# A change to a kernel

A Trainium2 kernel in Tile. Each change is traced through the code before it is run; then its result is given, and at the end why.

## The inputs

From the reference program:

~~~python
D_MODEL = 1024
BATCH = 1
SEQ = 512
DEPTH = 2
N_META = 16
MLA_HEADS = 8
Q_LORA = 384
KV_LORA = 256
QK_NOPE = 64
QK_ROPE = 32
V_HEAD = 64
ROPE_THETA = 10000.0
Q_BLOCK = 128
HG_HEADS = 4
HG_KDIM = 128
HG_VDIM = 128
HG_CHUNK = 64
D_FF = 2816
EPS = 1e-6
NEG_BIG = -1e30
F_MIN = 1e-20
MLA_WIDTH = MLA_HEADS * V_HEAD
HG_FWIDTH = HG_HEADS * HG_KDIM
HG_WIDTH = HG_HEADS * HG_VDIM
IN_SPLITS = (Q_LORA, KV_LORA, QK_ROPE, HG_FWIDTH, HG_FWIDTH, HG_WIDTH, HG_WIDTH, D_MODEL, D_MODEL)
D_IN = sum(IN_SPLITS)
DEPTH_2 = 1
SSM_WIDTH = D_MODEL // 2
SSM_GROUP = 16
SSM_GROUPS = SSM_WIDTH // SSM_GROUP
SSM_STATE = 64
N_HEADS = 8
HEAD_DIM = 64
ATTN_WIDTH = N_HEADS * HEAD_DIM
KV_DIM = HEAD_DIM
IDX_HEADS = 4
IDX_DIM = 64
INDEX_TOPK = 256
N_BRANCH = 2
D_FF_2 = -(-8 * D_MODEL // (3 * 256)) * 256
RMS_EPS = 1e-6
DT_MIN = 1e-3
DT_MAX = 1e-1
IN_SIZES = (SSM_WIDTH, ATTN_WIDTH, KV_DIM, KV_DIM, IDX_HEADS * IDX_DIM, IDX_DIM, IDX_HEADS, N_BRANCH * D_MODEL)
def setup_inputs(seed=0):
    out = dict(first_inputs(seed))
    for name, value in second_inputs(seed + 1).items():
        if name != "x":
            out[name + "_2"] = value
    return out
def setup_inputs(seed=0):
    import zlib
    import numpy as np
    out = dict(_drawn_inputs(seed))
    spreads = {}
    factors = {'ffn1_norm': 3.308,
     'mix_norm': 3.058,
     'q_norm': 8.0,
     'kv_norm': 8.0,
     'hg_lb_raw': 2.827,
     'hg_norm': 4.759,
     'ffn2_norm': 3.972,
     'norm1_g_2': 4.723,
     'A_re_2': 64.0,
     'A_im_2': 36.392,
     'log_dt_2': 36.976,
     'B_re_2': 51.296,
     'B_im_2': 51.168,
     'C_re_2': 51.352,
     'C_im_2': 51.816,
     'b_glu_2': 44.317,
     'q_norm_g_2': 8.0,
     'k_norm_g_2': 8.0,
     'idx_k_norm_g_2': 7.672,
     'norm2_g_2': 3.569}
    for name, (base, spread) in spreads.items():
        noise = np.random.default_rng([zlib.crc32(name.encode()), seed]).standard_normal(out[name].shape)
        drawn = base * np.exp(spread * noise) if base else spread * noise
        out[name] = __import__('jax').numpy.asarray(drawn.astype(out[name].dtype))
    for name, factor in factors.items():
        out[name] = (out[name] * factor).astype(out[name].dtype)
    return out
~~~

## The kernel

This version passes the check below. Parts that the changes do not touch are left out, as marked.

~~~python
import math
import numpy as np
import concourse.bass as bass
import concourse.tile as tile
from concourse import mybir
F32 = mybir.dt.float32
F32R = mybir.dt.float32r
U8 = mybir.dt.uint8
AF = mybir.ActivationFunctionType
OP = mybir.AluOpType
PSUM = bass.MemoryType.PSUM
D = 1024
KT = D // 128
SEQ = 512
META = 16
L = SEQ + META
DEPTH = 2
MLA_HEADS = 8
HG_HEADS = 4
# ... lines 20 to 119 left out
def pack(a):
    out = {}
    xt = a["x"][0].T.reshape(KT, 128, SEQ).transpose(1, 0, 2)
    mt = a["meta_tokens"].T.reshape(KT, 128, META).transpose(1, 0, 2)
# ... lines 124 to 129 left out
    def gain(n, l):
        if n in pairs:
            return np.concatenate([a[k][l] for k in pairs[n]])
        return a[n] if l is None else a[n][l]
    out["gains"] = np.concatenate([gain(n, l).reshape(-1, 128).T for n, l in GAINS], axis=1)
# ... lines 135 to 145 left out
def constants():
    c = {}
    pos = np.concatenate([META + np.arange(SEQ), np.arange(META)]).astype(np.float32)
# ... lines 149 to 151 left out
    c["rope"] = np.concatenate([np.ones((64, L), np.float32), cos, cos, -sin, sin], axis=0)
    i = np.arange(128)
    tri = np.where(i[None, :] <= i[:, None], 0.0, NEG).astype(np.float32)
    c["mask"] = np.concatenate([np.zeros((128, 384), np.float32), tri, np.zeros((128, META), np.float32)], axis=1)
# ... lines 156 to 159 left out
    reset = np.ones((128, L), np.float32)
    reset[:, ::128] = 0.0
    c["reset"] = reset
    row = np.concatenate([np.arange(8)[::-1], 1 + np.arange(8), np.arange(8), np.arange(64), np.arange(64) > 0])
    c["steps"] = np.broadcast_to(row.astype(np.float32), (128, len(row)))
# ... lines 165 to 170 stand in the diff
        self.cost, self.fn, self.chunks = cost, fn, tuple(chunks)
def weave(*lists):
    totals = [max(sum(i.cost for i in x), 1e-9) for x in lists]
    at, done, out = [0] * len(lists), [0.0] * len(lists), []
    while True:
        live = [n for n in range(len(lists)) if at[n] < len(lists[n])]
# ... lines 177 to 183 left out
class Kernel:
    N_SLOT = 74
    H = 4
# ... lines 187 to 193 stand in the diff
        self.small = ctx.enter_context(tc.tile_pool(name="small", bufs=4))
        self.dram = ctx.enter_context(tc.tile_pool(name="dram", bufs=1, space=bass.MemoryType.DRAM))
        psum = ctx.enter_context(tc.tile_pool(name="psum", bufs=1, space=PSUM))
        self.psum = psum
        self.free_slots = list(range(self.N_SLOT))
        self.peak = 0
        self.uid = 0
        self.prog = []
    def bank(self):
        self.uid += 1
        return self.psum.tile([128, 512], F32, tag="bank", bufs=8, name=f"bank_{self.uid}")
    def alloc(self, name, dt=F32, n=L):
# ... lines 206 to 219 left out
    def run(self):
# ... lines 221 to 224 left out
        def dma(i):
            idx, nk, m, _ = CHUNKS[order[i]]
            t = self.wp.tile([128, 1024], F32, tag=f"raw{i % self.RAW}", name=f"raw_{i}")
            self.nc.sync.dma_start(t[:, :nk * m], self.ins["w"][idx, :, :nk * m])
            raws[i] = t
        def split(i):
            _, nk, m, _ = CHUNKS[order[i]]
            n = nk * m
# ... lines 233 to 239 stand in the diff
                                       lo[:, :n].rearrange("p (k m) -> p k m", k=nk))
        def ahead(top):
# ... lines 242 to 262 left out
    def mm3(self, ps, w, x, k, wk, cols, start, stop, m=128):
        hi, lo = w
        xh, xl = x
        mm = self.nc.tensor.matmul
        for p, (c0, c1) in zip(ps, cols):
            mm(p, hi[:, wk, :m], xh[k][:, c0:c1], start=start, stop=False)
            mm(p, hi[:, wk, :m], xl[k][:, c0:c1], start=False, stop=False)
            mm(p, lo[:, wk, :m], xh[k][:, c0:c1], start=False, stop=stop)
    def accum(self, n):
        cols = [(0, 264), (264, 528)] if n == L else [(0, n)]
        return [self.bank()[:, :c1 - c0] for c0, c1 in cols], cols
    def fl(self, x):
        return x.bitcast(F32)
    def split_x(self, src, n, name, scale=None, lo="gpsimd"):
# ... lines 277 to 290 stand in the diff
    def rms_factor(self, srcs, n, width, name, over=None):
        nc = self.nc
        over = self.ones if over is None else over
        r = self.alloc(name)
        v = self.alloc("var")
        segs = [(0, 264), (264, 528)] if n == L else [(0, n)]
        for c0, c1 in segs:
# ... lines 298 to 312 stand in the diff
        nc.vector.tensor_tensor(r[:, :n], r[:, :n], v[:, :n], op=OP.mult)
    def prep(self, m, n, gname, l, st):
        nc = self.nc
        h = self.h[m]
        xh, xl = self.split_x(h, n, "x", scale=self.gain(gname, l, m))
# ... lines 318 to 324 stand in the diff
            nc.vector.tensor_tensor(st["sum"][:, :n], st["sum"][:, :n], sq[:, :n], op=OP.add)
            self.free(sq)
# ... lines 327 to 331 left out
    def ffn(self, tag, n, st, alpha, nxt):
# ... lines 333 to 336 left out
                nc.vector.tensor_tensor(t[:, a:b], p, st["R"][:, a:b], op=OP.mult)
        def evac_gate(pg, cols):
# ... lines 339 to 352 stand in the diff
        def gu(j):
# ... lines 354 to 411 left out
    def dense(self, name, n, evac, st, nk=KT, k0=0, m=128, x=None, done=None, chunk=True):
# ... lines 413 to 415 left out
        for i, (a, b) in enumerate(segs):
            at = {}
            for ka in range(0, nk, step):
                def fn(a=a, b=b, at=at, ks=range(ka, min(ka + step, nk)), last=i == len(segs) - 1):
# ... lines 420 to 422 left out
                    xx = x() if x else (st["xh"], st["xl"])
                    for k in ks:
                        self.mm3([at["ps"]], w, xx, k, k0 + k, [(a, b)], k == 0, k == nk - 1, m)
                    if ks[-1] == nk - 1:
                        if not x:
                            self.prep_end(L, st)
                        evac(at["ps"], a, b)
                        if last and done:
# ... lines 431 to 433 left out
    def times_r(self, S, st, key, rows=128, steps=None):
        def evac(bk, a, b):
            if key not in S:
                S[key] = self.alloc(key.replace(".", "_"))
            if steps:
                self.nc.vector.tensor_tensor(S[key][:, :b].rearrange("p (j c) -> p c j", j=steps),
                                             bk.rearrange("p (c j) -> p c j", j=steps),
                                             st["R"][:, :b].rearrange("p (c j) -> p c j", j=steps), op=OP.mult)
            else:
                self.nc.vector.tensor_tensor(S[key][:rows, a:b], bk, st["R"][:rows, a:b], op=OP.mult)
        return evac
    def attention(self, units, geom, q, k, bias, sc, values, put):
        nc = self.nc
        U = {}
        def s_pass(u):
            h, qt = units[u]
            c0, n, nb, meta = geom(qt)
            qa, ka = q(h)[:, c0:c0 + n], k(h)
            wr = 128 * nb
            w = wr + META * meta
# ... lines 454 to 456 left out
            if meta:
                pm = ps[:n, wr:w] if w <= 512 else self.bank()[:n, :META]
                nc.tensor.matmul(pm, qa, ka[:, SEQ:L], start=True, stop=True)
            p = self.alloc("p")
            nm = self.small.tile([128, 1], F32, name="nm")
            sm = self.small.tile([128, 1], F32, name="sm")
            w0 = min(w, 512)
            nc.vector.tensor_tensor_reduce(p[:n, :w0], ps[:n, :w0], bias(qt)[:, :w0], -sc, 3e38, OP.add, OP.min, nm[:n])
# ... lines 465 to 471 stand in the diff
        def t_pass(u):
            h, qt = units[u]
            c0, n, nb, meta = geom(qt)
# ... lines 475 to 480 left out
            if meta:
                pm = ps[:META, 128 * nb:128 * nb + n] if nb < 4 else self.bank()[:META, :n]
                nc.tensor.transpose(pm, p[:n, 128 * nb:128 * nb + META], self.ident[:n, :n])
            def cp(d, s):
# ... lines 485 to 491 stand in the diff
                cp(ptm[:, :n], pm)
            self.free(p)
            U[u] = (pt, ptm, ri)
        def o_pass(u):
            h, qt = units[u]
            c0, n, nb, meta = geom(qt)
            pt, ptm, ri = U.pop(u)
            bk = self.bank()[:n, :64]
            for b in range(nb):
                nc.tensor.matmul(bk, pt[:, 128 * b:128 * b + n], values(b, h), start=b == 0, stop=b == nb - 1 and not meta)
            if meta:
                nc.tensor.matmul(bk, ptm[:, :n], values(4, h), start=nb == 0, stop=True)
            nc.vector.tensor_scalar(put(h, qt)[:n, 64 * (h % 2):64 * (h % 2) + 64], bk, ri[:n], None, op0=OP.mult)
            if pt is not None:
# ... lines 506 to 508 left out
        def width(u):
            _, _, nb, meta = geom(units[u][1])
            return 128 * nb + META * meta
        for t in range(n + 2):
            if t < n:
                items.append(Item(0.0017 * width(t) + 0.1, lambda t=t: s_pass(t)))
            if 0 <= t - 1 < n:
                items.append(Item(0.00085 * width(t - 1) + 0.1, lambda t=t: t_pass(t - 1)))
            if 0 <= t - 2:
                items.append(Item(0.00088 * width(t - 2) + 0.1, lambda t=t: o_pass(t - 2)))
        return items
    def meta_tile(self, name):
        return self.small.tile([META, 128], F32, name=name, bufs=2)
    def o_turn(self, o, om, n):
        nc = self.nc
        ot = self.alloc("ot")
# ... lines 525 to 535 stand in the diff
        for m in range(KT):
# ... lines 537 to 540 left out
    def merge(self, tag, n, S, st, nxt):
        nc = self.nc
        M = ([], [])
        c3 = 0.22 * 3
# ... lines 545 to 551 stand in the diff
                if i < KT:
# ... lines 553 to 593 left out
    def split_y(self, S, key, src, n):
        S[key] = ([], [])
        for j in range(4):
            t = S.pop((src, j))
# ... lines 598 to 601 left out
    def mixer(self, l, st, nxt):
        nc = self.nc
        nq = L if l == 0 else SEQ
        qts = ([4] if l == 0 else []) + [0, 1, 2, 3]
        S = {}
        def dense(name, n, evac, **kw):
            return self.dense(name, n, evac, st, **kw)
        def times_r(key):
            return self.times_r(S, st, key)
        def low_rank(name, count, gname, n, width):
            items = []
# ... lines 613 to 619 stand in the diff
                sqs = [S.pop(f"{name}sq.{m}") for m in range(count)]
                r = self.rms_factor(sqs, n, width, "r" + name)
                self.free(*sqs)
                hs, ls = [], []
                for m in range(count):
                    c = S.pop(f"{name}.{m}")
                    nc.vector.scalar_tensor_tensor(c[:, :n], c[:, :n], self.gain(gname, l, m), r[:, :n],
# ... lines 627 to 634 left out
        def kpe_evac(bk, a, b):
# ... lines 636 to 639 left out
            nc.vector.tensor_tensor(kt[64:128, a:b], bk[64:128], st["R"][64:128, a:b], op=OP.mult)
# ... lines 641 to 645 left out
        def values():
            hs, ls = S["ckv"]
            hi, lo = self.split_of[f"v{l}"]
            vs = []
            for b in range(5):
                c0, nt = (128 * b, 128) if b < 4 else (SEQ, META)
                bk = self.bank()[:nt, :512]
                for k in range(2):
# ... lines 654 to 660 stand in the diff
            items = []
            name = f"qk{l}.{j}"
            def q_evac(h):
                def evac(bk, a, b):
# ... lines 665 to 668 left out
                    nc.vector.tensor_tensor(q[0:96, a:b], bk[0:96], self.rope[0:96, a:b], op=OP.mult)
                    nc.vector.tensor_tensor(t[64:96, a:b], bk[96:128], self.rope[96:128, a:b], op=OP.mult)
                    nc.gpsimd.tensor_tensor(q[64:96, a:b], q[64:96, a:b], t[64:96, a:b], op=OP.add)
                return evac
            def k_evac(bk, a, b):
                for i in range(2):
                    h = 2 * j + i
# ... lines 676 to 682 stand in the diff
                             done=lambda h=h: self.free(S.pop(("qt", h))))
                items += part
            items += dense(name, L, k_evac, chunk=False, nk=2, k0=6, x=lambda: S["ckv"])
            return items
        def att_items(j):
            def geom(qt):
                return (128 * qt, 128, qt + 1, True) if qt < 4 else (SEQ, META, 0, True)
            def bias(qt):
                return self.mask[:, 384 - 128 * qt:L] if qt < 4 else self.mask[:META, 384:384 + META]
            def values(b, h):
                return S["v"][b][:128 if b < 4 else META, 64 * h:64 * h + 64]
# ... lines 694 to 698 left out
            def finish():
                o, om = S.pop(("o", j))
                S["ot", j] = self.o_turn(o, om, nq)
# ... lines 702 to 705 left out
            items = self.attention(units, geom, lambda h: S["q", h][0:96], lambda h: S["k", h][0:96], bias, 96 ** -0.5,
                                   values, put)
            return items + [Item(0.6, finish)]
        def hg_dense(j):
            items = []
            for n, w in (("f", L), ("i", L), ("q", nq), ("g", nq)):
                items += dense(f"h{n}{l}.{j}", w, times_r(f"z{n}.{j}"))
            return items
        def hg_items(j):
            X = {}
# ... lines 716 to 734 stand in the diff
                self.free(t, t2, t3)
                X.update(q=zq, b=zf, g=zg, k=k)
            def trans(src, key, real):
                t = self.alloc(key, n=SEQ)
                self.uid += 1
                tm = self.small.tile([META, 128], F32, name=key + "m", bufs=2)
# ... lines 741 to 750 stand in the diff
                trans(z, "vt", 4)
                self.free(z)
            def state_in():
                b, k = X["b"], X["k"]
                e = self.alloc("kh")
                b3 = b[:, :384].rearrange("p (c t) -> p c t", c=3)
# ... lines 757 to 770 stand in the diff
                trans(X["kh"], "kt", 3)
                self.free(X.pop("kh"))
            def states():
# ... lines 774 to 780 left out
                s = self.alloc("st", n=SEQ)
                nc.vector.tensor_copy(s[:, :128], bk7[:, 384:512])
                for c in range(3):
                    nc.vector.scalar_tensor_tensor(s[:, 128 * c + 128:128 * c + 256], s[:, 128 * c:128 * c + 128], X["eb"][:, c:c + 1],
# ... lines 785 to 787 left out
                a = self.alloc("A", n=SEQ)
                nc.gpsimd.memset(a[:, :SEQ], 0.0)
                X["a"] = a
                if l == 0:
                    am = self.small.tile([META, META], F32, name="am")
                    nc.gpsimd.memset(am, 0.0)
                    X["am"] = am
            def el(i):
                h = LEVELS[i]
                n = L if l == 0 and h <= 8 else SEQ
                b, q, k = X["b"], X["q"], X["k"]
                d = self.alloc("X")
                def view(t):
# ... lines 801 to 808 stand in the diff
            def take(i, lhs, rhs):
# ... lines 810 to 824 left out
                if h == 64:
                    nc.vector.tensor_copy(a[:64, :SEQ].rearrange("p (c t) -> p c t", c=4)[:, :, 64:],
                                          ps[:64, :256].rearrange("p (c t) -> p c t", c=4))
                elif h:
                    nc.vector.copy_predicated(a[:, :SEQ].rearrange("p (c s two h) -> p c s two h", c=4, two=2, h=h)[:, :, :, 1, :],
                                              second(self.lmask[:, i, :])[:, None].to_broadcast([128, 4, two, h]),
                                              ps[:, :256].rearrange("p (c s h) -> p c s h", c=4, h=h))
                else:
                    nc.vector.copy_predicated(a[:, :SEQ].rearrange("p (c t) -> p c t", c=4),
                                              self.lmask[:, i:i + 1, :].to_broadcast([128, 4, 128]),
                                              ps.rearrange("p (c t) -> p c t", c=4))
                if meta:
                    m = META // 2 if h else META
                    pm = (ps[:META, 256:256 + m] if h else self.bank()[:META, :m])
                    nc.tensor.matmul(pm, lhs[:, SEQ:L], second(rhs[:, SEQ:L]), start=True, stop=True)
                    if h:
                        pm = pm.rearrange("p (s h) -> p s h", h=h)
                    nc.vector.copy_predicated(second(X["am"][:, :]), second(self.lmask[:META, i, :META]), pm)
# ... lines 843 to 850 left out
            def out():
                a, s, qh = X.pop("a"), X.pop("s"), X.pop("qh")
                vt, vm = X.pop("vt")
                bk7 = self.bank()
                for c in range(4):
                    sl = slice(128 * c, 128 * c + 128)
                    nc.tensor.matmul(bk7[:, sl], vt[:, sl], a[:, sl], start=True, stop=False)
                    nc.tensor.matmul(bk7[:, sl], s[:, sl], qh[:, sl], start=False, stop=True)
                o = self.alloc("ho")
                nc.vector.tensor_copy(o[:, :SEQ], bk7[:, :SEQ])
                if l == 0:
                    pm = self.bank()
                    nc.tensor.matmul(pm[:, :META], vm, X.pop("am"), start=True, stop=True)
# ... lines 864 to 870 stand in the diff
            def norm():
                sq, o = X.pop("sq"), X.pop("o")
                r = self.rms_factor([sq], nq, 128, "ro")
                nc.vector.scalar_tensor_tensor(o[:, :nq], o[:, :nq], self.gain("hg_norm", l, 0), r[:, :nq], op0=OP.mult, op1=OP.mult)
                self.free(sq, r)
# ... lines 876 to 883 left out
        ckv, ckv_norm = low_rank("ckv", 2, "kv_norm", L, 256)
        cq, cq_norm = low_rank("cq", 3, "q_norm", nq, 384)
        d0 = hg_dense(0)
        h1, h2 = len(d0) // 4, len(d0) // 2
        self.prog += ckv + dense(f"kpe{l}", L, kpe_evac, done=kpe_done) + [ckv_norm] + cq + d0[:h1] + [cq_norm] + d0[h1:h2]
        self.add(7.0, values, [f"v{l}"])
        self.prog += qk_items(0) + d0[h2:]
        gates = self.gate_items(str(l), nq, S, st)
        for j in range(4):
# ... lines 893 to 900 left out
            if j == 3:
                cut = len(gates) - len(gates) // 4
                self.prog += weave(att_items(j) + [Item(0.0, lambda: self.free(*S.pop("v")))], hg_items(j), gates[:cut])
                self.prog += [Item(0.0, lambda: (self.split_y(S, "ya", "ot", nq), self.split_y(S, "yb", "y", nq)))] + gates[cut:]
            else:
                self.prog += weave(att_items(j), hg_items(j), nextd)
        self.merge(str(l), nq, S, st, nxt)
    def reduce_angle(self, t, w):
# ... lines 909 to 912 left out
            nc.vector.scalar_tensor_tensor(t, w, -c, t, op0=OP.mult, op1=OP.add)
# ... lines 914 to 922 stand in the diff
        for name, shape in (("win", [128, 2, 16, 128]), ("wo", [128, 2, 16, 128]), ("k", [16, 32, 240]),
                            ("rot", [128, 3, 16, 64]), ("u", [SEQ, SEQ]), ("y", [SEQ, SEQ])):
            dr[name] = self.dram.tile(shape, F32, name="s5_" + name)
        X = {}
# ... lines 927 to 929 left out
        def params():
            self.half_pi = self.cst.tile([128, 1], F32, name="half_pi")
            nc.gpsimd.memset(self.half_pi, math.pi / 2)
            pa = X["pa"] = self.alloc("s5a")
            nc.sync.dma_start(pa[:, :48].rearrange("p (a i) -> p a i", a=3), self.ins["s5a"])
            X["pb"] = [self.alloc("s5b"), self.alloc("s5b")]
            for i in range(2):
                nc.sync.dma_start(X["pb"][i][:, :512].rearrange("p (a i q) -> p a i q", a=2, q=16), self.ins["s5b"][:, 2 * i:2 * i + 2])
            steps = X["steps"] = self.alloc("steps")
            nc.sync.dma_start(steps[:, :152], self.ins["steps"])
            dd = X["dd"] = self.alloc("s5d")
            nc.sync.dma_start(dd[:16, :32], self.ins["s5d"])
# ... lines 942 to 945 left out
        def small():
# ... lines 947 to 957 stand in the diff
            tt(sn, sn, mag, mul)
# ... lines 959 to 971 left out
            X.update(x=xx, th=th, cr=cr, ci=ci, w16=w, mag8=t1, t0=t0)
# ... lines 973 to 999 left out
        def magnitudes():
            steps, t = X["steps"], X["t"]
            pr, pi = X["pt"]
            def v(a):
# ... lines 1004 to 1016 stand in the diff
            def v(t):
# ... lines 1018 to 1022 left out
        def rotation_out(hf):
# ... lines 1024 to 1029 left out
            tt(v(w), X["mag8"][:, sl, None].to_broadcast([128, 8, 64]), steps[:, None, 88:152].to_broadcast([128, 8, 64]), mul)
# ... lines 1031 to 1051 left out
        def w_in_turn(qr, ri):
            t = X.pop("wi")
# ... lines 1054 to 1060 stand in the diff
            t = cmul(qr, 8, X["pb"][1], 2 * ri)
            nc.sync.dma_start(dr["wo"][:, ri, 4 * qr:4 * qr + 4, :], t[:, :512].rearrange("p (i n) -> p i n", i=4))
# ... lines 1063 to 1081 left out
                w = self.small.tile([16, 4, 16], F32, name="dsk", bufs=2)
# ... lines 1083 to 1098 left out
    def prep_2(self, m, st):
        nc = self.nc
        n = SEQ
# ... lines 1102 to 1115 stand in the diff
        if m < KT - 1:
            return
        rf = self.rms_factor([st["sum", 0]], n, D, "rf")
        ps = self.accum(n)[0][0]
# ... lines 1120 to 1129 left out
    def block_2(self, st, nxt):
        nc = self.nc
        n = SEQ
        S = {}
# ... lines 1134 to 1137 left out
                nc.gpsimd.tensor_tensor(h[:, :n], h[:, :n], st["rf"][:, :n], op=mul)
            self.free(st.pop("rf"))
# ... lines 1140 to 1161 stand in the diff
        def score(qt, h):
            w = 128 * (qt + 1)
            row = slice(64 * (h % 2), 64 * (h % 2) + 64)
            ki = S["kk" if h % 2 == 0 else "kk_"]
# ... lines 1166 to 1172 stand in the diff
            prev = self.mask[:, 384 - 128 * qt:512] if h == 0 else acc[:, :w]
            wi = S["vt"][:, 68 * qt + 64 + h:68 * qt + 65 + h]
            nc.vector.scalar_tensor_tensor(acc[:, :w], rel[:, :w], wi, prev, op0=mul, op1=add)
            self.free(rel)
        def top(qt, first, last):
            acc = S["sc", qt][:, :128 * (qt + 1)]
            for i in range(first, last):
# ... lines 1180 to 1182 left out
            if last == TOPK // 8:
                nc.vector.tensor_scalar(acc, acc, TAKEN, NEG, op0=OP.not_equal, op1=mul)
        def bias(qt):
            return S["sc", qt][:, :128 * (qt + 1)] if qt else self.mask[:, 384:512]
# ... lines 1187 to 1191 left out
        def att(qt):
            def q(h):
                return S[f"q.{h // 2}"][64 * (h % 2):64 * (h % 2) + 64]
            def k(h):
                return S["kk" if h % 2 else "kk_"][64 * (h % 2):64 * (h % 2) + 64]
            return self.attention([(h, qt) for h in range(8)], lambda qt: (128 * qt, 128, qt + 1, False), q, k, bias, 64 ** -0.5,
                                  lambda b, h: S["vt"][:, 68 * b:68 * b + 64], put)
        def finish():
            for j in range(4):
                o = S.pop(("o", j))
                S["ot", j] = self.o_turn(o, None, n)
                self.free(o)
            self.free(S.pop("kk"), S.pop("kk_"), S.pop("vt"), *[S.pop(f"qi.{m}") for m in range(2)],
                      *[S.pop(f"q.{m}") for m in range(4)], *[S.pop(("sc", qt)) for qt in (1, 2, 3)])
            self.split_y(S, "yb", "ot", n)
        def u_out(m):
# ... lines 1208 to 1211 left out
            src = dr["u"].rearrange("(g q) (j c) -> j q g c", q=16, j=8)
            for j in range(8):
                nc.sync.dma_start(t[16 * j:16 * j + 16, :n].rearrange("q (g c) -> q g c", g=8), src[j, :, 8 * m:8 * m + 8])
        def load(key, src, parts):
            t = S[key] = self.alloc("s5")
            v = t[:, :n].rearrange("p (i c) -> p i c", i=parts)
            nc.sync.dma_start(v, src)
# ... lines 1219 to 1290 left out
            nc.sync.dma_start(y[:, :n], dr["y"][128 * q:128 * q + 128])
        def gelu():
# ... lines 1293 to 1299 stand in the diff
                hs.append(hh)
                ls.append(ll)
                self.free(y)
            S["ygs"] = (hs, ls)
            S["ya"] = ([], [])
# ... lines 1305 to 1311 stand in the diff
                S["ya"][1].append(ll)
                self.free(z)
# ... lines 1314 to 1329 left out
        P += proj("kk2", "kk") + proj("qi2.0", "qi.0") + [item(kk_norm)] + proj("qi2.1", "qi.1") + proj("vw2", "vw", 68)
# ... lines 1331 to 1353 left out
    def setup(self, more):
        nc = self.nc
        self.consts_now()
        def const(name, shape, dt=F32, src=None):
            t = self.cst.tile(shape, dt, name=name)
            nc.sync.dma_start(t, self.ins[src or name])
# ... lines 1360 to 1362 left out
        for k in range(KT):
            t = self.alloc(f"h{k}")
            nc.sync.dma_start(t, self.ins["x"][:, k, :])
# ... lines 1366 to 1369 left out
    def setup_late(self):
        nc = self.nc
        def const(name, shape, dt=F32):
            t = self.cst.tile(shape, dt, name=name)
            nc.sync.dma_start(t, self.ins[name])
            return t
        self.mask = const("mask", [128, L])
        self.rope, self.reset = self.alloc("rope"), self.alloc("reset")
        nc.sync.dma_start(self.rope, self.ins["rope"])
        nc.sync.dma_start(self.reset, self.ins["reset"])
# ... lines 1380 to 1382 left out
        for i in range(2):
            t = self.alloc("lm")
            v = t[:, :512].rearrange("p (i c) -> p i c", i=4)
            nc.sync.dma_start(v, self.ins["lmask"][:, 4 * i:4 * i + 4])
            nc.vector.tensor_copy(self.lmask[:, 4 * i:4 * i + 4], v)
            self.free(t)
    def lower_bounds(self):
        nc = self.nc
        raw = self.lbr
        sm = self.cst.tile([128, 4, HG_HEADS], F32, name="lbw")
        mx, e0, e1 = sm[:, 0], sm[:, 1], sm[:, 2]
# ... lines 1394 to 1400 stand in the diff
        nc.vector.tensor_tensor(sm[:, 3], e0, e1, op=OP.add)
        self.lb1 = self.cst.tile([128, HG_HEADS], F32, name="lb1")
        self.olb = self.cst.tile([128, HG_HEADS], F32, name="olb")
        nc.vector.tensor_tensor(self.lb1, sm[:, 3], e0, op=OP.subtract)
        nc.vector.tensor_scalar(self.olb, self.lb1, -1.0, 1.0, op0=OP.mult, op1=OP.add)
    def consts_now(self):
# ... lines 1407 to 1409 left out
        self.eps = self.cst.tile([128, 1], F32, name="eps")
        nc.gpsimd.memset(self.eps, EPS)
    def build(self):
# ... lines 1413 to 1418 left out
        st, nxt = begin("ffn1_norm", 0, L)
# ... lines 1420 to 1424 left out
        for l in range(DEPTH):
            n2 = L if l == 0 else SEQ
            st_m, nxt_m = begin("mix_norm", l, L)
            at = len(self.prog)
            self.ffn(f"a{l}", L, st, 0.5, nxt_m)
# ... lines 1430 to 1436 left out
            if l == 0:
                st, nxt = begin("ffn1_norm", 1, L)
# ... lines 1439 to 1443 left out
        st_c, nxt_c = begin("norm2_g_2", 0, SEQ)
        self.block_2(st_2, nxt_c)
        self.ffn("c", SEQ, st_c, 1.0, self.store)
    def store(self, m):
        self.nc.sync.dma_start(self.out[:, m, :], self.h[m][:, :SEQ])
def kernel(**inputs):
# ... lines 1450 to 1454 left out
    ins = {k: nc.dram_tensor(f"in_{k}_dram", v.shape, mybir.dt.from_np(v.dtype), kind="ExternalInput").ap()
# ... lines 1456 to 1464 left out
~~~

## The check

Each version is built for the chip and then run in the instruction-level simulator with its race detector on. The run must end, and the outputs must be finite and agree with the reference within bounds. A version can fail by a data race, a semaphore race, a deadlock, NaN or inf, wrong values, a read of memory that it has not written, or a refusal by the build. The simulator fills memory that was never written with NaN and refuses most reads of bytes that still belong to an earlier tile. Tile gives a tile its slot at its first write; tiles of one tag take their slots in the order in which the code first writes them, while other ready work may be reordered; a deadlock over slots is found when the kernel is built. The race detector takes semaphore waits and drains, with what follows from them, as order. Queue order serves between TensorE's matmuls and transposes, except in the row-tile case below; on another engine it does not order a compute instruction's write after an earlier compute instruction's read, whatever the distance. It also counts as data races, when nothing orders them, two engines on one PSUM bank and 32-partition quadrant, reads included; two matmuls from different row tiles of one tiling mode into one bank and quadrant; and two Pool instructions in which different Q7 cores both read or both write the same 16 partitions, the cores being counted from each operand's start partition. A wait on an engine's compute instruction covers its earlier compute instructions. Most reads of SBUF or PSUM bytes last written under another tensor's name are refused, padding included.

## Change 1, to the kernel above

~~~diff
--- before.py
+++ after.py
@@ -165,6 +165,22 @@
     half = np.arange(128) // 64
     c["halves"] = (half[:, None] == half[None, :]).astype(np.float32)
     return c
+PLAIN = (AF.Copy, AF.Identity, AF.Square, AF.Relu, AF.Abs)
+class Scalar:
+    def __init__(self, tc):
+        self.tc, self.e, self.last = tc, tc.nc.scalar, None
+    def chain(self, i):
+        i = i.ins
+        if self.last is not None:
+            self.tc.add_manual_dep(i, self.last.name, mybir.DependencyInfo(mybir.DependencyClass.NoSync, mybir.DependencyReason.DATA),
+                                   reason="tables")
+        self.last = i
+    def activation(self, out, in_, func, **kw):
+        i = self.e.activation(out, in_, func, **kw)
+        if func not in PLAIN:
+            self.chain(i)
+    def preload_act_table_set(self, name):
+        self.chain(self.e.preload_act_table_set(name))
 class Item:
     __slots__ = ("cost", "chunks", "fn")
     def __init__(self, cost, fn, chunks=()):
@@ -187,7 +203,7 @@
     RAW = 3
     def __init__(self, ctx, tc, ins, out):
         self.tc, self.nc, self.ins, self.out = tc, tc.nc, ins, out
-        ctx.enter_context(tc.manual_schedule(engines={mybir.EngineType.Activation}))
+        self.sc = Scalar(tc)
         self.slots = ctx.enter_context(tc.tile_pool(name="slots", bufs=1))
         self.cst = ctx.enter_context(tc.tile_pool(name="cst", bufs=1))
         self.wp = ctx.enter_context(tc.tile_pool(name="wp", bufs=1))
@@ -233,7 +249,7 @@
             t = raws.pop(i)
             hi = self.wp.tile([128, 1024], F32R, tag=f"hi{i % self.H}", name=f"whi_{i}")
             lo = self.wp.tile([128, 1024], F32R, tag=f"lo{i % self.H}", name=f"wlo_{i}")
-            self.nc.scalar.activation(hi[:, :n], t[:, :n], AF.Copy)
+            self.sc.activation(hi[:, :n], t[:, :n], AF.Copy)
             e = self.nc.vector if i % 3 == 0 else self.nc.gpsimd
             e.tensor_tensor(lo[:, :n], t[:, :n], hi[:, :n].bitcast(F32), op=OP.subtract)
             self.split_of[order[i]] = (hi[:, :n].rearrange("p (k m) -> p k m", k=nk),
@@ -277,14 +293,14 @@
         nc = self.nc
         h, l = self.alloc(name + "h", F32R), self.alloc(name + "l", F32R)
         if scale is None:
-            nc.scalar.activation(h[:, :n], src[:, :n], AF.Copy)
+            self.sc.activation(h[:, :n], src[:, :n], AF.Copy)
             getattr(nc, lo).tensor_tensor(l[:, :n], src[:, :n], self.fl(h[:, :n]), op=OP.subtract)
         else:
-            nc.scalar.activation(h[:, :n], src[:, :n], AF.Copy, scale=scale)
+            self.sc.activation(h[:, :n], src[:, :n], AF.Copy, scale=scale)
             nc.vector.scalar_tensor_tensor(l[:, :n], src[:, :n], scale, self.fl(h[:, :n]), op0=OP.mult, op1=OP.subtract)
         return h, l
     def ln_exp(self):
-        self.nc.scalar.preload_act_table_set("natural_log_exp_and_others")
+        self.sc.preload_act_table_set("natural_log_exp_and_others")
     def gain(self, name, l, k):
         o, _ = GAINS[name, l]
         return self.gains[:, o + k:o + k + 1]
@@ -298,15 +314,15 @@
             p = self.bank()[:, :c1 - c0]
             for j, s in enumerate(srcs):
                 nc.tensor.matmul(p, over, s[:, c0:c1], start=j == 0, stop=j == len(srcs) - 1)
-            nc.scalar.activation(v[:, c0:c1], p, AF.Identity, scale=1.0 / width, bias=self.eps)
+            self.sc.activation(v[:, c0:c1], p, AF.Identity, scale=1.0 / width, bias=self.eps)
         self.rsqrt(r, v, n)
         self.free(v)
         return r
     def rsqrt(self, r, v, n):
         nc = self.nc
         self.ln_exp()
-        nc.scalar.activation(r[:, :n], v[:, :n], AF.Ln)
-        nc.scalar.activation(r[:, :n], r[:, :n], AF.Exp, scale=-0.5)
+        self.sc.activation(r[:, :n], v[:, :n], AF.Ln)
+        self.sc.activation(r[:, :n], r[:, :n], AF.Exp, scale=-0.5)
         nc.vector.tensor_tensor(v[:, :n], v[:, :n], r[:, :n], op=OP.mult)
         nc.vector.tensor_tensor(v[:, :n], v[:, :n], r[:, :n], op=OP.mult)
         nc.vector.tensor_scalar(v[:, :n], v[:, :n], -0.5, 1.5, op0=OP.mult, op1=OP.add)
@@ -318,7 +334,7 @@
         st["xh"].append(xh)
         st["xl"].append(xl)
         sq = self.alloc("sq")
-        nc.scalar.activation(sq[:, :n], h[:, :n], AF.Square)
+        self.sc.activation(sq[:, :n], h[:, :n], AF.Square)
         if m == 0:
             st["sum"] = sq
         else:
@@ -339,14 +355,14 @@
             t = self.alloc("t")
             scaled(t, pg, cols)
             s = self.alloc("s")
-            nc.scalar.activation(s[:, :n], t[:, :n], AF.Silu)
+            self.sc.activation(s[:, :n], t[:, :n], AF.Silu)
             return t, s
         def evac_up(j, pu, cols, t, s):
             scaled(t, pu, cols)
             nc.vector.tensor_tensor(t[:, :n], t[:, :n], s[:, :n], op=OP.mult)
             self.free(s)
             gh, gl = self.alloc("gh", F32R), self.alloc("gl", F32R)
-            nc.scalar.activation(gh[:, :n], t[:, :n], AF.Copy)
+            self.sc.activation(gh[:, :n], t[:, :n], AF.Copy)
             nc.vector.tensor_tensor(gl[:, :n], t[:, :n], self.fl(gh[:, :n]), op=OP.subtract)
             self.free(t)
             g[j] = (gh, gl)
@@ -465,7 +481,7 @@
             if w > 512:
                 n0, nm = nm, self.small.tile([128, 1], F32, name="nm2")
                 nc.vector.tensor_tensor_reduce(p[:n, w0:w], pm, bias(qt)[:, w0:w], -sc, n0[:n], OP.add, OP.min, nm[:n])
-            nc.scalar.activation(p[:n, :w], p[:n, :w], AF.Exp, scale=-1.0, bias=nm[:n], accum_out=sm[:n])
+            self.sc.activation(p[:n, :w], p[:n, :w], AF.Exp, scale=-1.0, bias=nm[:n], accum_out=sm[:n])
             ri = self.small.tile([128, 1], F32, name="ri")
             nc.vector.reciprocal(ri[:n], sm[:n])
             U[u] = (p, ri)
@@ -485,7 +501,7 @@
                 if u % 2:
                     nc.vector.tensor_copy(d, s)
                 else:
-                    nc.scalar.activation(d, s, AF.Copy)
+                    self.sc.activation(d, s, AF.Copy)
             if nb:
                 cp(pt[:, :128 * nb], ps[:, :128 * nb])
             if meta:
@@ -525,11 +541,11 @@
         ps = self.bank()
         for qt in range(4):
             nc.tensor.transpose(ps[:, 128 * qt:128 * qt + 128], o[:, 128 * qt:128 * qt + 128], self.ident)
-        nc.scalar.activation(ot[:, :SEQ], ps, AF.Copy)
+        self.sc.activation(ot[:, :SEQ], ps, AF.Copy)
         if n == L:
             pm = self.bank()
             nc.tensor.transpose(pm[:, :META], om, self.ident[:META, :META])
-            nc.scalar.activation(ot[:, SEQ:L], pm[:, :META], AF.Copy)
+            self.sc.activation(ot[:, SEQ:L], pm[:, :META], AF.Copy)
         return ot
     def gate_items(self, tag, n, S, st):
         items = []
@@ -545,7 +561,7 @@
         def sigma(m):
             for g in "ab":
                 t = S[f"g{g}.{m}"]
-                nc.scalar.activation(t[:, :n], t[:, :n], AF.Sigmoid)
+                self.sc.activation(t[:, :n], t[:, :n], AF.Sigmoid)
         def project(m):
             w = self.split_of[f"pj{tag}.{m}"]
             for i in ((0, 1) if m == 0 else (m + 1,)):
@@ -613,7 +629,7 @@
             for m in range(count):
                 def done(m=m):
                     sq = self.alloc("sq")
-                    nc.scalar.activation(sq[:, :n], S[f"{name}.{m}"][:, :n], AF.Square)
+                    self.sc.activation(sq[:, :n], S[f"{name}.{m}"][:, :n], AF.Square)
                     S[f"{name}sq.{m}"] = sq
                 items += dense(f"{name}{l}.{m}", n, times_r(f"{name}.{m}"), done=done)
             def norm():
@@ -654,7 +670,7 @@
                     for i, (x, w) in enumerate(((hs, hi), (ls, hi), (hs, lo))):
                         nc.tensor.matmul(bk, x[k][:, c0:c0 + nt], w[:, k, :], start=k == 0 and i == 0, stop=k == 1 and i == 2)
                 t = self.alloc(f"v{b}")
-                nc.scalar.activation(t[:nt, :512], bk, AF.Copy)
+                self.sc.activation(t[:nt, :512], bk, AF.Copy)
                 vs.append(t)
             S["v"] = vs
         def qk_items(j):
@@ -676,7 +692,7 @@
                     if ("k", h) not in S:
                         S["k", h] = self.alloc("k")
                         nc.gpsimd.tensor_copy(S["k", h][64:96, :], S["kr"][64:96, :])
-                    nc.scalar.activation(S["k", h][0:64, a:b], bk[64 * i:64 * i + 64], AF.Copy)
+                    self.sc.activation(S["k", h][0:64, a:b], bk[64 * i:64 * i + 64], AF.Copy)
             for i in range(2):
                 h = 2 * j + i
                 part = dense(name, nq, q_evac(h), chunk=i == 0, nk=3, k0=3 * i, x=lambda: S["cq"],
@@ -716,19 +732,19 @@
             def start():
                 zq, zf, zg = S.pop(f"zq.{j}"), S.pop(f"zf.{j}"), S.pop(f"zg.{j}")
                 t = self.alloc("t")
-                nc.scalar.activation(t[:, :L], zf[:, :L], AF.Sigmoid)
+                self.sc.activation(t[:, :L], zf[:, :L], AF.Sigmoid)
                 k = self.alloc("k")
-                nc.scalar.activation(k[:, :L], zf[:, :L], AF.Sigmoid, scale=-1.0)
+                self.sc.activation(k[:, :L], zf[:, :L], AF.Sigmoid, scale=-1.0)
                 t2 = self.alloc("t2")
-                nc.scalar.activation(t2[:, :nq], zq[:, :nq], AF.Sigmoid)
+                self.sc.activation(t2[:, :nq], zq[:, :nq], AF.Sigmoid)
                 t3 = self.alloc("t3")
-                nc.scalar.activation(t3[:, :nq], zg[:, :nq], AF.Sigmoid)
+                self.sc.activation(t3[:, :nq], zg[:, :nq], AF.Sigmoid)
                 if l > 0:
                     nc.vector.tensor_scalar(t[:, :L], t[:, :L], self.olb[:, j:j + 1], self.lb1[:, j:j + 1], op0=OP.mult, op1=OP.add)
                     nc.vector.tensor_scalar(k[:, :L], k[:, :L], self.olb[:, j:j + 1], None, op0=OP.mult)
                 nc.vector.tensor_scalar(t[:, :L], t[:, :L], F_MIN, None, op0=OP.max)
-                nc.scalar.preload_act_table_set("natural_log")
-                nc.scalar.activation(t[:, :L], t[:, :L], AF.Ln)
+                self.sc.preload_act_table_set("natural_log")
+                self.sc.activation(t[:, :L], t[:, :L], AF.Ln)
                 nc.vector.tensor_tensor_scan(zf[:, :L], self.reset[:, :L], t[:, :L], 0.0, op0=OP.mult, op1=OP.add)
                 nc.vector.scalar_tensor_tensor(zq[:, :nq], zq[:, :nq], 128 ** -0.5, t2[:, :nq], op0=OP.mult, op1=OP.mult)
                 nc.gpsimd.tensor_tensor(zg[:, :nq], zg[:, :nq], t3[:, :nq], op=OP.mult)
@@ -741,10 +757,10 @@
                 ps = self.bank()
                 for c in range(real):
                     nc.tensor.transpose(ps[:, 128 * c:128 * c + 128], src[:, 128 * c:128 * c + 128], self.ident)
-                nc.scalar.activation(t[:, :128 * real], ps[:, :128 * real], AF.Copy)
+                self.sc.activation(t[:, :128 * real], ps[:, :128 * real], AF.Copy)
                 pm = self.bank() if real == 4 else ps[:, 384:512]
                 nc.tensor.transpose(pm[:META, :128], src[:, SEQ:L], self.ident)
-                nc.scalar.activation(tm, pm[:META, :128], AF.Copy)
+                self.sc.activation(tm, pm[:META, :128], AF.Copy)
                 X[key] = (t, tm)
             def v_tok():
                 z = S.pop(f"zi.{j}")
@@ -757,14 +773,14 @@
                 last = b3[:, :, 127:128]
                 nc.gpsimd.tensor_tensor(e[:, :384].rearrange("p (c t) -> p c t", c=3), last.to_broadcast([128, 3, 128]), b3, op=OP.subtract)
                 nc.gpsimd.tensor_tensor(e[:, SEQ:L], b[:, L - 1:L].to_broadcast([128, META]), b[:, SEQ:L], op=OP.subtract)
-                nc.scalar.activation(e[:, :384], e[:, :384], AF.Exp)
-                nc.scalar.activation(e[:, SEQ:L], e[:, SEQ:L], AF.Exp)
+                self.sc.activation(e[:, :384], e[:, :384], AF.Exp)
+                self.sc.activation(e[:, SEQ:L], e[:, SEQ:L], AF.Exp)
                 nc.vector.tensor_tensor(e[:, :384], e[:, :384], k[:, :384], op=OP.mult)
                 nc.vector.tensor_tensor(e[:, SEQ:L], e[:, SEQ:L], k[:, SEQ:L], op=OP.mult)
                 eb = self.small.tile([128, 3], F32, name="eb")
-                nc.scalar.activation(eb, last.rearrange("p c o -> p (c o)"), AF.Exp)
+                self.sc.activation(eb, last.rearrange("p c o -> p (c o)"), AF.Exp)
                 qh = self.alloc("qh")
-                nc.scalar.activation(qh[:, :SEQ], b[:, :SEQ], AF.Exp)
+                self.sc.activation(qh[:, :SEQ], b[:, :SEQ], AF.Exp)
                 nc.gpsimd.tensor_tensor(qh[:, :SEQ], qh[:, :SEQ], X["q"][:, :SEQ], op=OP.mult)
                 X.update(kh=e, eb=eb, qh=qh)
             def k_tok():
@@ -801,8 +817,8 @@
                     return t[:, :n].rearrange("p (s two h) -> p s two h", two=2, h=h)
                 bv, dv = view(b), view(d)
                 nc.gpsimd.tensor_tensor(dv, bv, bv[:, :, 0:1, h - 1:h].to_broadcast([128, n // (2 * h), 2, h]), op=OP.subtract)
-                nc.scalar.activation(dv[:, :, 1, :], dv[:, :, 1, :], AF.Exp)
-                nc.scalar.activation(dv[:, :, 0, :], dv[:, :, 0, :], AF.Exp, scale=-1.0)
+                self.sc.activation(dv[:, :, 1, :], dv[:, :, 1, :], AF.Exp)
+                self.sc.activation(dv[:, :, 0, :], dv[:, :, 0, :], AF.Exp, scale=-1.0)
                 nc.vector.tensor_tensor(dv[:, :, 1, :], dv[:, :, 1, :], view(q)[:, :, 1, :], op=OP.mult)
                 nc.vector.tensor_tensor(dv[:, :, 0, :], dv[:, :, 0, :], view(k)[:, :, 0, :], op=OP.mult)
                 X["x", i] = d
@@ -864,7 +880,7 @@
                     nc.vector.tensor_copy(o[:, SEQ:L], pm[:, :META])
                 self.free(a, s, qh, vt)
                 sq = self.alloc("sq")
-                nc.scalar.activation(sq[:, :nq], o[:, :nq], AF.Square)
+                self.sc.activation(sq[:, :nq], o[:, :nq], AF.Square)
                 nc.gpsimd.tensor_tensor(o[:, :nq], o[:, :nq], X["g"][:, :nq], op=OP.mult)
                 self.free(X.pop("g"))
                 X.update(o=o, sq=sq)
@@ -914,9 +930,9 @@
         nc.vector.tensor_scalar(t, t, PI_IN, -PI_IN, op0=OP.min, op1=OP.max)
     def sin_cos(self, t, s, c):
         nc = self.nc
-        nc.scalar.activation(s, t, AF.Sin)
-        nc.scalar.activation(t, t, AF.Abs)
-        nc.scalar.activation(c, t, AF.Sin, scale=-1.0, bias=self.half_pi)
+        self.sc.activation(s, t, AF.Sin)
+        self.sc.activation(t, t, AF.Abs)
+        self.sc.activation(c, t, AF.Sin, scale=-1.0, bias=self.half_pi)
     def s5_setup_items(self):
         nc = self.nc
         dr = self.s5 = {}
@@ -947,11 +963,11 @@
             pa = X["pa"]
             col = [pa[:, 16 * i:16 * i + 16] for i in range(33)]
             ar, ai, dt, xx, th, w, mag, sn, cs, nr, den, cr, ci, t0, t1 = col[:15]
-            nc.scalar.activation(dt, dt, AF.Exp)
+            self.sc.activation(dt, dt, AF.Exp)
             tt(xx, ar, dt, mul)
             tt(th, ai, dt, mul)
             self.reduce_angle(th, w)
-            nc.scalar.activation(mag, xx, AF.Exp)
+            self.sc.activation(mag, xx, AF.Exp)
             nc.vector.tensor_copy(t0, th)
             self.sin_cos(t0, sn, cs)
             tt(cs, cs, mag, mul)
@@ -1004,13 +1020,13 @@
                 return a[:, :384].rearrange("p (i s) -> p i s", s=24)
             st24 = steps[:, None, :24].to_broadcast([128, 16, 24])
             tt(v(t), X["x"][:, :, None].to_broadcast([128, 16, 24]), st24, mul)
-            nc.scalar.activation(t[:, :384], t[:, :384], AF.Exp)
+            self.sc.activation(t[:, :384], t[:, :384], AF.Exp)
             tt(pr[:, :384], pr[:, :384], t[:, :384], mul)
             tt(pi[:, :384], pi[:, :384], t[:, :384], mul)
             self.free(t)
             nc.vector.tensor_scalar(X["t0"], X["th"], 8.0, None, op0=mul)
             self.reduce_angle(X["t0"], X["w16"])
-            nc.scalar.activation(X["mag8"], X["x"], AF.Exp, scale=8.0)
+            self.sc.activation(X["mag8"], X["x"], AF.Exp, scale=8.0)
         def rotation(hf):
             steps = X["steps"]
             a, w, s, c = (self.alloc("rot") for _ in range(4))
@@ -1054,7 +1070,7 @@
             ps = self.bank()
             for i in range(4):
                 nc.tensor.transpose(ps[:, 128 * i:128 * i + 128], t[:, 128 * i:128 * i + 128], self.ident)
-            nc.scalar.activation(t[:, :512], ps, AF.Copy)
+            self.sc.activation(t[:, :512], ps, AF.Copy)
             nc.sync.dma_start(dr["win"][:, ri, 4 * qr:4 * qr + 4, :], t[:, :512].rearrange("p (i n) -> p i n", i=4))
             self.free(t)
         def w_out(qr, ri):
@@ -1102,14 +1118,14 @@
         h = self.h[m]
         for i in range(2):
             sq = self.alloc("sq")
-            nc.scalar.activation(sq[:, :n], h[:, :n], AF.Square)
+            self.sc.activation(sq[:, :n], h[:, :n], AF.Square)
             if m == 0:
                 st["sum", i] = sq
             else:
                 nc.vector.tensor_tensor(st["sum", i][:, :n], st["sum", i][:, :n], sq[:, :n], op=OP.add)
                 self.free(sq)
             if i == 0:
-                nc.scalar.activation(h[:, :n], h[:, :n], AF.Copy, scale=self.gain("final_norm", None, m))
+                self.sc.activation(h[:, :n], h[:, :n], AF.Copy, scale=self.gain("final_norm", None, m))
         xh, xl = self.split_x(h, n, "x", scale=self.gain("norm1_g_2", 0, m))
         st["xh"].append(xh)
         st["xl"].append(xl)
@@ -1140,22 +1156,22 @@
         def head_norm(key, gname):
             e = S[key]
             sq = self.alloc("sq")
-            nc.scalar.activation(sq[:, :n], e[:, :n], AF.Square)
+            self.sc.activation(sq[:, :n], e[:, :n], AF.Square)
             r = self.rms_factor([sq], n, 64, "r", self.halves)
             nc.vector.scalar_tensor_tensor(e[:, :n], e[:, :n], self.gain(gname, 0, 0), r[:, :n], op0=mul, op1=mul)
             self.free(sq, r)
         def kk_norm():
             head_norm("kk", "kk2")
             k2 = S["kk_"] = self.alloc("kk_")
-            nc.scalar.activation(k2[0:64, :n], S["kk"][64:128, :n], AF.Copy)
-            nc.scalar.activation(k2[64:128, :n], S["kk"][0:64, :n], AF.Copy)
+            self.sc.activation(k2[0:64, :n], S["kk"][64:128, :n], AF.Copy)
+            self.sc.activation(k2[64:128, :n], S["kk"][0:64, :n], AF.Copy)
         def vw_turn():
             e = S.pop("vw")
             ps = self.bank()
             for b in range(4):
                 nc.tensor.transpose(ps[:, 68 * b:68 * b + 68], e[:68, 128 * b:128 * b + 128], self.ident[:68, :68])
             t = S["vt"] = self.alloc("vt")
-            nc.scalar.activation(t[:, :272], ps[:, :272], AF.Copy)
+            self.sc.activation(t[:, :272], ps[:, :272], AF.Copy)
             wi = t[:, :272].rearrange("p (b c) -> p b c", c=68)[:, :, 64:68]
             nc.vector.tensor_scalar(wi, wi, 64 ** -0.5 * 4 ** -0.5, None, op0=mul)
             self.free(e)
@@ -1166,7 +1182,7 @@
             ps = self.bank()[:, :w]
             nc.tensor.matmul(ps, S[f"qi.{h // 2}"][row, 128 * qt:128 * qt + 128], ki[row, :w], start=True, stop=True)
             rel = self.alloc("rel")
-            nc.scalar.activation(rel[:, :w], ps, AF.Relu)
+            self.sc.activation(rel[:, :w], ps, AF.Relu)
             if h == 0:
                 S["sc", qt] = self.alloc("sc")
             acc = S["sc", qt]
@@ -1293,7 +1309,7 @@
             S["yg"], hs, ls = [], [], []
             for q in range(4):
                 y, t = S.pop(("yf", q)), self.alloc("yg")
-                nc.scalar.activation(t[:, :n].rearrange("p (c j) -> p c j", j=8), y[:, :n].rearrange("p (j c) -> p c j", j=8),
+                self.sc.activation(t[:, :n].rearrange("p (c j) -> p c j", j=8), y[:, :n].rearrange("p (j c) -> p c j", j=8),
                                      AF.Gelu_apprx_tanh)
                 hh, ll = self.split_x(t, n, "yg")
                 S["yg"].append(t)
@@ -1305,7 +1321,7 @@
         def glu(m):
             def evac(bk, a, b):
                 z = self.alloc("z")
-                nc.scalar.activation(z[:, :n], bk, AF.Sigmoid, bias=self.gain("b_glu_2", 0, m))
+                self.sc.activation(z[:, :n], bk, AF.Sigmoid, bias=self.gain("b_glu_2", 0, m))
                 nc.vector.tensor_tensor(z[:, :n], z[:, :n], S["yg"][m][:, :n], op=mul)
                 hh, ll = self.split_x(z, n, "ya")
                 S["ya"][0].append(hh)
@@ -1394,7 +1410,7 @@
         nc.vector.tensor_tensor(mx, raw[:, 0], raw[:, 1], op=OP.max)
         nc.vector.tensor_tensor(e0, raw[:, 0], mx, op=OP.subtract)
         nc.vector.tensor_tensor(e1, raw[:, 1], mx, op=OP.subtract)
-        nc.scalar.activation(sm[:, 1:3], sm[:, 1:3], AF.Exp)
+        self.sc.activation(sm[:, 1:3], sm[:, 1:3], AF.Exp)
         nc.vector.tensor_tensor(mx, e0, e1, op=OP.add)
         nc.vector.reciprocal(mx, mx)
         nc.vector.tensor_tensor(sm[:, 1:3], sm[:, 1:3], sm[:, 0:1].to_broadcast([128, 2, HG_HEADS]), op=OP.mult)
~~~

### Trace

1. The hunks, in order.
- `PLAIN` and `class Scalar` are new. The class wraps the Scalar engine's `activation` and `preload_act_table_set`; each non-plain function gets a NoSync edge through `chain`.
- `Kernel.__init__`: `tc.manual_schedule(engines={Activation})` goes and `self.sc = Scalar(tc)` comes. No pool changes.
- `split`, `split_x`, `ln_exp`: weight split (tags `raw{i % 3}`, `hi{i % 4}`), operand split, and preload go through the wrapper.
- `rms_factor`, `rsqrt`, `prep`: Identity out of a bank, Ln, Exp, Square.
- `evac_gate`, `evac_up`: Silu, Copy.
- `s_pass`, `cp`, `o_turn`: Exp with `accum_out`, and Copy from banks.
- `sigma`, `low_rank`, `values`, `k_evac`: Sigmoid, Square, Copy.
- `start`, `trans`, `state_in`, `el`, `out`: four Sigmoids, preload `natural_log`, Ln, Exps, Copies, Square.
- `sin_cos`, `small`, `magnitudes`, `w_in_turn`: Sin, Abs, Exp, Copy.
- `prep_2`, `head_norm`, `kk_norm`, `vw_turn`, `score`, `gelu`, `glu`, `lower_bounds`: the same rewriting.
Operands, shapes and indices stay as they were in every call.

2. New names. `self.sc` is set in `__init__` before anything shown is traced. Does it collide with `sc`? In `attention(self, units, geom, q, k, bias, sc, values, put)`, `sc` is a local number, used as `-sc`; the Exp call says `self.sc.activation`. `S["sc", qt]` is a dictionary key. All three are distinct. `tc.nc.scalar` in the wrapper is the same engine as `self.nc.scalar`, since `kernel` hands both from one context as far as printed.

3. Return values. The wrapper's `activation` returns None. Every printed call is a bare statement, `gelu`'s two-line call included; keywords `scale`, `bias`, `accum_out` pass through `**kw`. Positional order is `out, in_, func` in each. In `chain`, `i = i.ins` needs the builder object of both calls to carry `.ins`. Nothing printed proves it for `preload_act_table_set`; this remains a small unknown.

4. Direction of the edge. Could `add_manual_dep(i, self.last.name, ...)` be reversed and close a cycle? First trips: call 1 has `last` None, adds nothing, and sets `last = i1`. Call 2 records from `i2` to the name of `i1`. Call 3 records from `i3` to `i2`. The documented argument order is from-instruction, then a name, and the sibling `issue_after(ins)` "adds a NoSync edge to ins from each instruction" traced later. So the from-side is the later instruction, which follows the one named. The chain therefore points backward in trace order everywhere, as data dependencies do.

5. Are NoSync edges enough? Both ends lie on the Scalar engine, whose queue is strict FIFO, so a table load and the following ACTIVATE start in scheduled order. The edge is needed only for table state. Memory order is tracked separately: operand accesses generate their own dependencies and waits. For `rsqrt`: Ln writes `r`, Exp reads and writes `r`; the tracked read-after-write gives a semaphore wait, independent of the edge.

6. Table state for chained functions. Trace `start`: Sigmoids t, k, t2, t3, then preload `natural_log`, then Ln. All are in the chain, so no Exp from `el` or Silu can fall between preload and Ln. In `rsqrt`: preload, Ln, Exp are adjacent in the chain. A middle trip, with `s_pass` Exp after `glu` Sigmoid: no preload stands there, and none stood there before; the Trainium skill (ScalarE: Activation LUTs) states that a back-end pass puts a load before every activation that needs one. Chained order equals trace order, so the sequence of table-hungry functions is unchanged.

7. Table state for plain functions. Could a floating Copy, Identity, Square, Relu or Abs meet a set without it? That page says cheap functions appear in every set and names relu, copy, identity and abs. Square is listed with the one-ULP functions, not explicitly as filler. Suppose it were missing from a set: the load-placing pass would insert a load, and a later Ln would get its own. That costs time, not values. Gelu_apprx_tanh and Silu are not in `PLAIN` and are chained.

8. What the removed block enforced. `manual_schedule` kept all Scalar instructions in trace order. Now plain ones may move. Which accesses relied on that order? Take `k_evac`: Copy writes `S["k", h][0:64, a:b]`, while Pool writes rows 64 to 96; the score matmul reads rows 0 to 96. The tile dependencies hold the matmul behind both. Take `sin_cos`: Sin reads `t`, Abs writes `t` in place, Sin reads it again. Abs is unchained, but the write after read on `t` holds it behind the first Sin, and the second Sin reads its output. `prep_2`: Square i=0 reads `h`, Copy rescales `h` in place, Square i=1 reads it; same-tile tracking holds all three in order. `kk_norm` copies read `S["kk"]` after the vector write; tracked.

9. PSUM. Do moved plain evacuations collide with another engine in one bank? `t_pass` writes `ps` and possibly `pm` in the same bank; `cp` reads both through one engine according to `u % 2`. `trans` with `real` 3: Copy reads `ps[:, :384]`, then a transpose writes `ps[:, 384:512]` in the same bank. Same-bank accesses by two engines within one tensor are serialized in tracked order, and separate tiles are never in one bank while live. Moving Copy cannot place it beside the transpose.

10. Slots: can free reordering block? Weight split: raw tags rotate by 3 and hi/lo by 4. Split 0 writes `hi0`, split 3 `hi3`, split 4 `hi0` again and waits for the matmuls that read chunk `order[0]`. Those matmuls are traced earlier, as in the fixed-order version (`ahead` is left out). The 8 banks: bank 9's first write waits for the release of one of the first eight, whose readers were traced before in the fixed-order version. Tiles of a tag still take first writes in code order.

11. Does the chain add a wait against that? Take chained Exp E of unit 5 waiting on bank or slot X: its predecessor in the chain was traced earlier, whose inputs and slot releases were also traced earlier. With each slot's earlier uses traced before it is written again, as step 10 has it for this kernel, every edge (data, release, chain) leads from later to earlier trace position, so no cycle can form. The old schedule obeyed a total order on the engine; the new one is a subset of those edges, and the old order remains feasible. A greedy choice cannot spoil it, because a plain Copy taken early only takes a slot that is its tag's next in code order.

12. Small tiles. `nm`, `sm`, `ri` have 4 buffers; Exps are chained, so `accum_out` writes follow unit order. `tm` has 2 buffers and is written by plain Copy; a third waits for its matmul readers of the first, traced before. `am` is untouched. Never-written bytes: each read region keeps its writer, since no call was dropped.

13. Weighing. Forecast: a pass. The riskiest new freedom is the unchained in-place Copy on `h` in `prep_2` between two Squares; same-tile access tracking closes it. The chance of failure lies in the builder's handling of `.ins` on the preload, and in the edge direction, which the wording on `issue_after` supports.

Verdict before the run: it passes the check (chance of passing: 85 in 100).

### Result

The version passed the check.

## Why change 1 passed

A near version deadlocked:

~~~text
DeadlockException: Deadlock detected!
Tile whi_8_644 (needed by I-646, InstActivation from kernel.py::179) is waiting for a slot of tag 'hi0' of pool 'wp' (bufs=1); all of that tag's slots are held by whi_4_314.
Tile dsk_2676 (needed by I-2677, InstTensorTensor from kernel.py::945) is waiting for a slot of tag 'dsk' (without tag= or offset=, a tile's tag is its name) of pool 'small' (bufs=2); all of that tag's slots are held by dsk_1928, dsk_1933.
[cut]
~~~

From that version to this one:

~~~diff
--- before.py
+++ after.py
@@ -173,5 +173,5 @@
         i = i.ins
         if self.last is not None:
-            self.tc.add_manual_dep(self.last, i.name, mybir.DependencyInfo(mybir.DependencyClass.NoSync, mybir.DependencyReason.DATA),
+            self.tc.add_manual_dep(i, self.last.name, mybir.DependencyInfo(mybir.DependencyClass.NoSync, mybir.DependencyReason.DATA),
                                    reason="tables")
         self.last = i
~~~

The place where it could most easily have broken is the direction of the edge in `chain`. The printed code records `self.tc.add_manual_dep(i, self.last.name, ...)`: `i` is the new call and `self.last` the chained call before it, so the later one depends on the earlier one. These edges then point the same way as data and slot dependencies.

The near version wrote `add_manual_dep(self.last, i.name, ...)`. Its deadlock shows that the first argument is the instruction that waits. Each chained call then waited for its successor, although later work needs earlier results.

Its message fits. `whi_8_644` needs tag `'hi0'` (8 % 4 = 0), held by `whi_4_314` (4 % 4 = 0). That slot frees only when its readers have run. Likely those readers, or work before them, wait behind a chained activation that the reversed edges hold; the cut message does not name the pair. The two `dsk` slots likely stay held for the same reason.

The argument's meaning comes from the two results, since the signature's names alone do not define it. The removed `manual_schedule` is replaced by order among the non-`PLAIN` activations and the table preloads only; tracked accesses order the rest.

On a chip. No chip run of this version is shown, and a pass in the simulator leaves that open.

The trace in hindsight. Step 4 decided it: "the from-side is the later instruction". It inferred this from the wording about `issue_after`, and the pair of runs now confirms it. Step 13 called the in-place Copy in `prep_2` the riskiest new freedom, but placed the chance of failure in `.ins` on the preload and in the edge direction; the near run shows that the direction was a real risk. The passing build also settles step 3's doubt about `.ins` on the preload.

Step 10 rested on the left-out body of `ahead`, and step 8 on an unstated meaning of `manual_schedule`. Step 11's claim that a greedy choice cannot spoil the schedule was argued, not proved; the build found no deadlock here.

To carry over. When a change replaces a fixed engine order by hand-made dependencies, establish which argument of the call is the waiting instruction, then follow the first two or three calls to see that the later one waits for the earlier one.
